# A change to a kernel

A Trainium2 kernel in Tile. Each change is traced through the code before it is run; then its result is given, and at the end why.

## The inputs

From the reference program:

~~~python
D_MODEL = 1024
BATCH = 1
SEQ = 512
DEPTH = 2
N_META = 16
CHUNK = 64
SUB = 16
RET_HEADS = 4
RET_DK = 128
RET_DV = 128
GLA_HEADS = 4
GLA_DK = 64
GLA_DV = 128
GLA_GATE_RANK = 16
GLA_TAU = 16.0
D_FF = 2816
CONV_W = 3
ROPE_BASE = 10000.0
EPS = 1e-6
RET_QK = RET_HEADS * RET_DK
RET_V = RET_HEADS * RET_DV
GLA_QK = GLA_HEADS * GLA_DK
GLA_V = GLA_HEADS * GLA_DV
D_MIX = RET_V + GLA_V
IN_SPLITS = (RET_QK, RET_QK, RET_V, RET_V, GLA_QK, GLA_QK, GLA_V, GLA_V, GLA_GATE_RANK)
IN_WIDTH = 2 * RET_QK + 2 * RET_V + 2 * GLA_QK + 2 * GLA_V + GLA_GATE_RANK
kernel_name = "hybrid_retention_gla_convffn"
_drawn_inputs = setup_inputs
def setup_inputs(seed: int = 0) -> dict:
    key = jax.random.key(seed)
    ks = jax.random.split(key, 18)
    nrm = lambda k, shape, s: jax.random.normal(k, shape, jnp.float32) * s
    gain = lambda k, shape: 1.0 + 0.02 * jax.random.normal(k, shape, jnp.float32)
    return {
        "x": nrm(ks[0], (BATCH, SEQ, D_MODEL), 1.0),
        "meta_tokens": nrm(ks[1], (N_META, D_MODEL), 1.0),
        "pre_mix_norm": gain(ks[2], (DEPTH, D_MODEL)),
        "w_in": nrm(ks[3], (DEPTH, D_MODEL, IN_WIDTH), D_MODEL ** -0.5),
        "gla_gate_w2": nrm(ks[4], (DEPTH, GLA_GATE_RANK, GLA_QK), GLA_GATE_RANK ** -0.5),
        "gla_gate_b": nrm(ks[5], (DEPTH, GLA_QK), 0.1),
        "ret_norm_w": gain(ks[6], (DEPTH, RET_V)),
        "gla_norm_w": gain(ks[7], (DEPTH, GLA_V)),
        "w_out": nrm(ks[8], (DEPTH, D_MIX, D_MODEL), D_MIX ** -0.5),
        "post_mix_norm": gain(ks[9], (DEPTH, D_MODEL)),
        "pre_ffn_norm": gain(ks[10], (DEPTH, D_MODEL)),
        "ffn_up": nrm(ks[11], (DEPTH, D_MODEL, 2 * D_FF), D_MODEL ** -0.5),
        "ffn_conv_w": nrm(ks[12], (DEPTH, CONV_W, 2 * D_FF), CONV_W ** -0.5),
        "ffn_conv_b": nrm(ks[13], (DEPTH, 2 * D_FF), 0.02),
        "ffn_down": nrm(ks[14], (DEPTH, D_FF, D_MODEL), D_FF ** -0.5),
        "post_ffn_norm": gain(ks[15], (DEPTH, D_MODEL)),
    }
def setup_inputs(seed=0):
    import zlib
    import numpy as np
    out = dict(_drawn_inputs(seed))
    spreads = {}
    factors = {'ret_norm_w': 2.885, 'gla_norm_w': 3.08, 'post_ffn_norm': 2.822}
    for name, (base, spread) in spreads.items():
        noise = np.random.default_rng([zlib.crc32(name.encode()), seed]).standard_normal(out[name].shape)
        drawn = base * np.exp(spread * noise) if base else spread * noise
        out[name] = __import__('jax').numpy.asarray(drawn.astype(out[name].dtype))
    for name, factor in factors.items():
        out[name] = (out[name] * factor).astype(out[name].dtype)
    return out
~~~

## The kernel

This version passes the check below. Parts that the changes do not touch are left out, as marked.

~~~python
import math
from contextlib import ExitStack
import concourse.bass as bass
import concourse.tile as tile
from concourse import mybir
from concourse._compat import with_exitstack
F16 = mybir.dt.float16
F32 = mybir.dt.float32
U8 = mybir.dt.uint8
AF = mybir.ActivationFunctionType
ALU = mybir.AluOpType
P = 128
NMETA = 16
SEQ = 512
L = NMETA + SEQ
D = 1024
KD = D // P
DEPTH = 2
INW = 3600
DFF = 2816
KF = DFF // P
NH = 4
# ... lines 23 to 25 left out
CHUNKS = [(0, 128), (128, 128), (256, 128), (384, 128), (512, 16)]
HALF = 256
SPLIT = 232
WN = max(272, L - SPLIT)
LEVELS = [1, 2, 4, 8, 16, 32, 64]
SX = 8.0
SW = 128.0
SA = 8.0
IXW = 1.0 / (SX * SW)
IW = 1.0 / SW
TICK = 2
STAGES = (8, 5)
# ... lines 38 to 46 stand in the diff
R_PRE, R_POST, R_PREF, R_POSTF, R_RET, R_GLA, R_GB = 0, 16, 32, 48, 64, 72, 80
NROW = 84
TILES = [("ga", 0)] + [(nm, h) for nm, n in (("gk", 2), ("gq", 2), ("gv", 4)) for h in range(n)]
TILES += [(nm, 2 * i + j) for i in range(2) for nm in ("rk", "rq", "rv") for j in range(2)]
TILES += [(nm, h) for nm in ("gr", "rg") for h in range(4)]
QAHEAD = 8
WFIRST = 6
HK = KF // 2
HT = SEQ // 2
# ... lines 56 to 61 stand in the diff
    t = pool.tile([shape[0], -(-n * size // CELL) * CELL // size], dt, tag=tag, name=name, **({"bufs": bufs} if bufs else {}))[:, :n]
    names = "abcdef"[: len(shape) - 1]
    return t if len(names) == 1 else t.rearrange(f"p ({' '.join(names)}) -> p {' '.join(names)}", **dict(zip(names, shape[1:])))
class Block:
    def __init__(self, kern, layer, src, nk, c0, w):
        self.kern, self.src, self.nk, self.c0, self.w = kern, src, nk, c0, w
        self.unit = self.st = None
# ... lines 69 to 75 stand in the diff
    def fetch(self):
        if self.unit is not None:
            return
        nc = self.kern.nc
        if self.st is None:
# ... lines 81 to 90 stand in the diff
            for j in range(1, self.unit.shape[2]):
                nc.gpsimd.tensor_copy(out=self.unit[:, :, j], in_=self.unit[:, :, 0])
class Quarter:
    FROM = {"w11": (0, 0), "t1": (0, 1), "t2": (1, 1), "w22": (1, 1), "t3": (0, 1), "w21": (1, 0), "t4": (1, 0)}
# ... lines 95 to 101 stand in the diff
        st = st[:, : self.nk]
        a, b = self.FROM[self.what]
        r0 = (a * HK + self.kk) * P
        load = self.kern.nc.sync.dma_start(st, self.src[r0 : r0 + self.nk * P, 512 * b : 512 * b + 512].rearrange("(k p) c -> p k c", p=P))
        self.kern.tc.keep_in_program_order(load)
        return st
    def fetch(self):
        if self.unit is not None:
            return
        kern, nc, kk = self.kern, self.kern.nc, self.kk
        add = lambda to, x: nc.vector.tensor_tensor(out=to, in0=to, in1=x, op=ALU.add)
        if self.what == "w11":
            x = self.acc["w11", kk] = self.load(kern.w11_place(kk))
        elif self.what == "w22":
            x = self.acc["w22", kk] = self.load()
        elif self.what == "w21":
            x = self.load()
# ... lines 119 to 125 stand in the diff
        nc.vector.scalar_tensor_tensor(out=self.unit[:, 1], in0=x, scalar=SW, in1=self.unit[:, 0], op0=ALU.mult, op1=ALU.subtract)
class Kern:
    def __init__(self, ctx, tc, a):
        self.tc, self.nc, self.a = tc, tc.nc, a
        nc = self.nc
# ... lines 131 to 137 stand in the diff
        self.pmm = pool("pmm", 3, space=bass.MemoryType.PSUM)
# ... lines 139 to 144 stand in the diff
        for _ in range(n):
            i = 0
# ... lines 147 to 153 left out
    def finish(self, gen):
        if gen in self.bg:
            self.bg.remove(gen)
        for _ in gen:
            pass
    def drain(self):
        while self.bg:
            self.tick(TICK)
# ... lines 162 to 168 stand in the diff
        return "stage%d" % layer, "st", STAGES[layer]
# ... lines 170 to 189 stand in the diff
            at += n
# ... lines 191 to 196 stand in the diff
    def first_gains(self, r0):
        nc = self.nc
        pt = self.mx([P, 16], "ptc")
# ... lines 200 to 208 stand in the diff
            nc.sync.dma_start(rows[0][off - 16 : off - 16 + n, :], a[nm].rearrange("l (t p) -> (l t) p", p=P))
        nc.sync.dma_start(rows[1][:88, :], a["ffn_conv_b"].rearrange("l (t p) -> (l t) p", p=P))
# ... lines 211 to 216 stand in the diff
        nc.tensor.transpose(pt[:, :n], rows[0][:n, :], self.ident[:n, :n])
        for i in range(4):
            nc.tensor.transpose(pt[:, 96 + 88 * i : 96 + 88 * (i + 1)], rows[1 + i][:88, :], self.ident[:88, :88])
        nc.vector.tensor_copy(self.par[:, 16:], pt[:, :n])
        nc.vector.tensor_scalar(out=self.pars[:, 16:], in0=pt[:, :32], scalar1=SX, scalar2=None, op0=ALU.mult)
        nc.vector.tensor_copy(self.cvec, pt[:, 96 : 96 + 352])
        yield
    def mixer_constants(self):
        nc, a, c = self.nc, self.a, self.const
        mf = self.g([P, len(LEVELS), 64], F32, "maskf")
# ... lines 227 to 241 stand in the diff
        t = self.sm([P, 10], "rs_t")
        r = self.sm([P, 10], "rs_r")
# ... lines 244 to 249 left out
    def split(self, dst, src, n0, n1):
        self.nc.scalar.activation(dst[:, 0, n0:n1], src, AF.Copy)
        self.nc.vector.tensor_tensor(out=dst[:, 1, n0:n1], in0=src, in1=dst[:, 0, n0:n1], op=ALU.subtract)
# ... lines 253 to 255 left out
        nk = -(-n // P)
        w = -(-n // nk)
        at = [min(i * w, n - w) for i in range(nk)]
        st = self.mx([P, 8], "nst")
        for i, c0 in enumerate(at):
# ... lines 261 to 263 left out
        bc = self.mx([P, WN], "nbc")
        for i, c0 in enumerate(at):
            self.spread(bc[:, c0 : c0 + w], r[:w, i : i + 1], w)
        out.append(bc)
    def sumsq(self, acc, k, src, n, last):
        nc = self.nc
        if k == 0:
            nc.scalar.activation(acc[:, :n], src, AF.Square)
        else:
            sq = self.sm([P, WN], "sq", bufs=3)
            nc.scalar.activation(sq[:, :n], src, AF.Square)
            eng = nc.vector if last else nc.gpsimd
            eng.tensor_tensor(out=acc[:, :n], in0=acc[:, :n], in1=sq[:, :n], op=ALU.add)
    def norms(self, m, acc, xh, n0, n1, rpost, rpre):
# ... lines 278 to 281 left out
        yield from self.token_rstd(acc, n0, n1, out)
        bc = out[0]
# ... lines 284 to 290 stand in the diff
            if k in (3, 6):
                yield
        yield
# ... lines 294 to 352 stand in the diff
        for i in range(2):
            x, acc = self.xs[t][i][:w], self.ss[:w, 2 * t + i : 2 * t + i + 1]
            if i:
                nc.vector.scalar_tensor_tensor(out=y[i][:w], in0=x, scalar=1.0, in1=x, op0=ALU.mult, op1=ALU.mult, accum_out=acc)
            else:
                nc.scalar.activation(y[i][:w], x, AF.Square, accum_out=acc)
    def row_rstd(self, t):
# ... lines 360 to 394 stand in the diff
        for k in range(KD):
            t = self.sm([P, WN], "tmp")
# ... lines 397 to 412 stand in the diff
        a = self.a
        self.blocks, self.key = [], {}
# ... lines 415 to 437 left out
    def block(self, *key, ahead=AHEAD):
        i = self.key[key]
        for j in range(i, min(len(self.blocks), i + ahead)):
            if j < i + self.blocks[j].ahead:
                self.blocks[j].fetch()
        return self.blocks[i].unit
    def project(self, u, evac, half, base=0):
        n0, n1 = ((base, SPLIT), (SPLIT, L))[half]
        ps = self.mm([P, WN], "pj")
        self.product(ps, [(u, k) for k in range(KD)], self.xh, n0, n1)
        evac(ps[:, : n1 - n0], n0, n1)
    def project_rank(self, u, out, half):
        nc = self.nc
        n0, n1 = ((0, SPLIT), (SPLIT, L))[half]
# ... lines 452 to 467 stand in the diff
            nc.tensor.transpose(pt[:, j, :], vt[:, j * P : (j + 1) * P], self.ident)
        nc.tensor.transpose(pt2[:w, :], vt[:, L - w : L], self.ident)
# ... lines 470 to 481 left out
        pt = self.mx([P, 4, P], "ptk")
# ... lines 483 to 486 left out
    def head_out(self, heads):
# ... lines 488 to 494 left out
        for i in range(1, 5):
            c0, wi = CHUNKS[i]
# ... lines 497 to 503 left out
        mv = self.sm([P, n, 5, 2], "mv")
        nc.gpsimd.memset(mv[:, :, 4, :], 1.0)
# ... lines 506 to 512 stand in the diff
        if ret:
            r = self.rstd(mv[:, 0, :, 1], 5, 1.0, self.decay[:, 1, heads[0][-1], :])
        else:
            q = self.sm([P, n, 5], "ms")
            nc.vector.tensor_tensor(out=q, in0=mv[:, :, :, 0], in1=mv[:, :, :, 0], op=ALU.mult)
            nc.vector.tensor_tensor(out=q, in0=q, in1=mv[:, :, :, 1], op=ALU.add)
            r = self.rstd(q.rearrange("p h i -> p (h i)"), 5 * n, 1.0, EPS * 64.0)
# ... lines 520 to 526 stand in the diff
                to = on[:, i, :] if i < 4 else ont
                rr = r[:wi, 5 * h + i : 5 * h + i + 1]
# ... lines 529 to 532 left out
        for (on, ont), (*_, wcol, gate, slot, _) in zip(onvs, heads):
# ... lines 534 to 536 left out
            for t0, t1, n0, n1 in [(0, 2, 0, HALF), (2, 5, HALF, L)]:
                yield
                pt = self.mx([P, WN], "pto")
# ... lines 540 to 547 left out
    def rope(self, ps, dst, n0, n1):
# ... lines 549 to 554 left out
        nc.vector.tensor_tensor(out=b[:, :n], in0=b[:, :n], in1=self.sinT[:, n0:n1], op=ALU.mult)
        nc.gpsimd.tensor_tensor(out=dst[:, n0:n1], in0=dst[:, n0:n1], in1=b[:, :n], op=ALU.add)
# ... lines 557 to 563 stand in the diff
        nc.tensor.matmul(pst, kT[:, L - P : L], qT[:, 512:528], start=True, stop=True)
        nc.vector.tensor_tensor(out=dg, in0=ps, in1=self.tri[:, None, :P].to_broadcast([P, 4, P]), op=ALU.mult)
# ... lines 566 to 573 left out
        ps = self.mx([P, P], "kv")
# ... lines 575 to 582 left out
        ps = self.mx([P, 4, P], "kv")
# ... lines 584 to 596 left out
        for i, (pr, n0, n1, z) in enumerate(parts):
            rows = slice(32 * i, 32 * i + 32)
            nc.tensor.matmul(z[:, : n1 - n0], self.w2[rows, pr * P : (pr + 1) * P], gaT[rows, n0:n1], start=True, stop=True)
        for pr, n0, n1, z in parts:
# ... lines 601 to 608 left out
        nc.scalar.activation(e, e, AF.Exp, scale=-1.0)
# ... lines 610 to 613 left out
        nc.scalar.activation(a, nb, AF.Exp, scale=0.25 / TAU)
# ... lines 615 to 642 left out
                nc.vector.copy_predicated(o4, m4, pst.rearrange("p (b l) -> p b l", l=lv))
    def gla_scores(self, kq, a, res):
# ... lines 645 to 651 stand in the diff
            for h in range(2):
                hs = slice(64 * h, 64 * h + 64)
# ... lines 654 to 661 left out
        tot, toff = a, 0
        xs = {}
        for step in range(len(LEVELS) + 1):
            if step < len(LEVELS):
# ... lines 666 to 682 left out
                tot = tn
# ... lines 684 to 687 left out
        res["in"] = [lambda i: dg[0][:, i, :] if i < 4 else dt[:, 0, :], lambda i: dg[1][:, i, :] if i < 4 else dt[:, 1, :]]
        yield
# ... lines 690 to 697 stand in the diff
        out, vnat, gates = {}, {}, {("gr", h): [None] for h in range(4)} | {("rg", h): [None] for h in range(4)}
        def evac(nm, h):
            def f(ps, n0, n1):
                if (nm, h) not in out:
                    out[nm, h] = self.g([P, L], F32, nm)
                    if base and nm in ("rq", "gr", "rg"):
                        nc.gpsimd.memset(out[nm, h][:, :base], 0.0)
                t = out[nm, h]
                if nm in ("rk", "rq"):
                    self.rope(ps, t, n0, n1)
                else:
                    nc.scalar.activation(t[:, n0:n1], ps, AF.Silu if nm in gates_n else AF.Copy, scale=IXW)
# ... lines 710 to 716 stand in the diff
                nc.gpsimd.memset(kq[pr][:, 1, :base], 0.0)
        def gla(pr):
# ... lines 719 to 738 left out
        def done(nm, h):
# ... lines 740 to 743 left out
            elif nm in ("gv", "rv"):
                self.bg.insert(0, vtr((nm, h)))
            elif nm == "rq":
# ... lines 747 to 762 stand in the diff
        self.rate = 1
        self.drain()
    def halves(self, l):
# ... lines 766 to 772 stand in the diff
        for n0, n1 in self.halves(l):
            acc = self.sm([P, WN], "acc", bufs=4)
            for ct in range(KD):
# ... lines 776 to 783 stand in the diff
        self.finish(gens[0])
        self.xh, self.later = xh, gens[1]
    def ffn_up(self, l):
        nc = self.nc
        base = 0 if l < DEPTH - 1 else 14
        lo = 0 if l < DEPTH - 1 else NMETA
        av = []
        us = {}
        def conv(u, c, col):
# ... lines 793 to 795 left out
            for i in (1, 0):
                d = 2 - i
                to = c[:, max(lo, d) :]
                nc.vector.scalar_tensor_tensor(out=to, in0=u[:, max(lo, d) - d : L - d], scalar=self.cvec[:, ci(i) : ci(i) + 1],
                                               in1=to, op0=ALU.mult, op1=ALU.add)
        def one(key, i, half):
# ... lines 802 to 808 stand in the diff
            nc.scalar.activation(u[:, n0:n1], ps[:, : n1 - n0], AF.Copy, scale=IXW)
            self.tick()
        pend = []
        keep, parts = {}, {nm: [None] * HK for nm in ("x11", "x12", "x22", "s1", "s2", "s3", "s4")}
        def quarters(col, ca, cg):
            halves = lambda t: t[:, lo:].rearrange("p (h n) -> p h n", h=2)
# ... lines 815 to 825 stand in the diff
                sub(f[:, 1], f[:, 0], f[:, 2])
                groups = [(f[:, :2], ("x11", "s3"), "early")]
# ... lines 828 to 834 left out
            for src, names, to in groups:
                t = keep[to][:, j] if to == "sums" else keep[to][:, j].rearrange("p (i n) t -> p i n t", i=2)
                nc.scalar.activation(t[:, 0], src, AF.Copy)
                nc.vector.tensor_tensor(out=t[:, 1], in0=src, in1=t[:, 0], op=ALU.subtract)
# ... lines 839 to 846 stand in the diff
            flush()
            pend.append((col, ca, cg))
        def flush():
            while pend:
                col, ca, cg = pend.pop()
                if l == DEPTH - 1:
# ... lines 853 to 861 stand in the diff
                one("upg", i, half)
                if half:
# ... lines 864 to 866 left out
        for i in range(ULEAD, KF):
# ... lines 868 to 870 left out
            finish(i)
        flush()
# ... lines 873 to 879 stand in the diff
        gens = []
        for g in range(2):
            for half, (n0, n1) in enumerate(hv):
                for ct in range(4 * g, 4 * g + 4):
                    ps = self.mm([P, WN], "pd")
                    units = []
                    for kk, nk in KPARTS:
# ... lines 887 to 894 stand in the diff
                    self.finish(gens[-1])
        self.finish(gens[0])
# ... lines 897 to 903 stand in the diff
        ss = self.sso
        def multiply(*products):
            for kk in range(0, HK, 2):
                for what, x, pss, more in products:
                    u = self.block(l, "dn", what, kk)
                    for s, ps in pss.items():
                        for k in range(kk, min(kk + 2, HK)):
                            xa, xb = (x[k][:, i, P * s : P * s + P] for i in range(2))
                            mm = lambda x, w, **kw: nc.tensor.matmul(ps, x, w, skip_group_check=more, **kw)
# ... lines 913 to 922 left out
        def result(t, i, ps, y, sign=1.0, op=ALU.add):
# ... lines 924 to 966 left out
            result(s + 2, 0, pa[s], None)
            final(s + 2)
# ... lines 969 to 979 stand in the diff
            av = self.ffn_up(l)
            if l < DEPTH - 1:
# ... lines 982 to 993 left out
    half = 64
# ... lines 995 to 1003 left out
    key = s[:, :, None] + np.array([0, P, 2 * P, 3 * P, L - P])
# ... lines 1005 to 1028 left out
~~~

## The check

Each version is built for the chip and then run in the instruction-level simulator with its race detector on. The run must end, and the outputs must be finite and agree with the reference within bounds. A version can fail by a data race, a semaphore race, a deadlock, NaN or inf, wrong values, a read of memory that it has not written, or a refusal by the build. The simulator fills memory that was never written with NaN and refuses most reads of bytes that still belong to an earlier tile. Tile gives a tile its slot at its first write; tiles of one tag take their slots in the order in which the code first writes them, while other ready work may be reordered; a deadlock over slots is found when the kernel is built.

## Change 1, to the kernel above

~~~diff
--- before.py
+++ after.py
@@ -38,9 +38,8 @@
 UNITS = 10
 SLOTS = 41
 AHEAD = 10
-LEAD = 7
+LEAD = (9, 10)
 ULEAD = 5
-MIX = (3, 7)
 WARM = 20
 IAW = 1.0 / (SA * SW)
 C_RQ, C_RK, C_RV, C_RG, C_GQ, C_GK, C_GV, C_GR, C_GA = 0, 512, 1024, 1536, 2048, 2304, 2560, 3072, 3584
@@ -56,6 +55,8 @@
 PRODUCTS = (("w11", "t1"), ("t2",), ("w22", "t3"), ("w21",), ("t4",))
 KPARTS = ((0, 8), (8, 8), (16, 6))
 CELL = 1056
+KINDS = (("rs_t", 10, 4), ("rs_r", 10, 4), ("sst", 1, 4))
+MIXKINDS = (("vnt", P, 6), ("mv", 20, 4), ("bst", 6, 8), ("ms", 10, 4), ("ont", P, 8), ("dgrt", 16, 4), ("dgt", 32, 2))
 def cell(pool, shape, dt, tag, name, bufs=None):
     n = math.prod(shape[1:])
     size = 2 if dt == F16 else 4
@@ -69,7 +70,10 @@
         self.ahead = 99
         self.layer = layer
     def load(self):
-        st = self.st = cell(self.kern.stage, [P, self.nk, self.w], F32, *self.kern.stage_of(self.layer))
+        if self.w < P:
+            st = self.st = self.kern.rank.rearrange("p (k c) -> p k c", c=self.w)
+        else:
+            st = self.st = cell(self.kern.stage, [P, KD, self.w], F32, *self.kern.stage_of(self.layer))[:, : self.nk]
         load = self.kern.nc.sync.dma_start(st, self.src[:, self.c0 : self.c0 + self.w].rearrange("(k p) c -> p k c", p=P))
         if self.layer:
             self.kern.tc.keep_in_program_order(load)
@@ -81,10 +85,10 @@
             self.load()
         st = self.st
         if self.w < P:
-            self.unit = cell(self.kern.wpool, [P, self.nk, P // (2 * self.w), 2, self.w], F16, "unit", "unit")
+            self.unit = cell(self.kern.wpool, [P, self.nk, P // (2 * self.w), 2, self.w], F16, "unit", "unit", UNITS)
             u = self.unit[:, :, 0].rearrange("p k i c -> p i k c")
         else:
-            u = self.unit = cell(self.kern.wpool, [P, 2, self.nk, self.w], F16, "unit", "unit")
+            u = self.unit = cell(self.kern.wpool, [P, 2, KD, self.w], F16, "unit", "unit", UNITS)[:, :, : self.nk]
         nc.scalar.activation(u[:, 0], st, AF.Copy, scale=SW)
         nc.vector.scalar_tensor_tensor(out=u[:, 1], in0=st, scalar=SW, in1=u[:, 0], op0=ALU.mult, op1=ALU.subtract)
         if self.w < P:
@@ -95,7 +99,7 @@
     def __init__(self, kern, src, what, kk, nk, acc):
         self.kern, self.src, self.what, self.kk, self.nk, self.acc = kern, src, what, kk, nk, acc
         self.unit = None
-        self.ahead = QAHEAD
+        self.ahead = QAHEAD if what not in ("w11", "t1") or kk < WFIRST else min(QAHEAD, WFIRST + 1)
     def load(self, st=None):
         if st is None:
             st = cell(self.kern.stage, [P, 2, 512], F32, *self.kern.stage_of(DEPTH))
@@ -119,7 +123,7 @@
         else:
             x = self.acc.pop(("w22", kk)) if self.what == "t3" else self.acc["w11", kk]
             add(x, self.load())
-        self.unit = cell(kern.wpool, [P, 2, 2, 512], F16, "unit", "unit")[:, :, : self.nk]
+        self.unit = cell(kern.wpool, [P, 2, 2, 512], F16, "unit", "unit", UNITS)[:, :, : self.nk]
         high = nc.scalar.activation(self.unit[:, 0], x, AF.Copy, scale=SW)
         if self.what in ("w11", "t1"):
             kern.tc.keep_in_program_order(high)
@@ -131,7 +135,7 @@
         pool = lambda name, bufs, **kw: ctx.enter_context(tc.tile_pool(name=name, bufs=bufs, **kw))
         self.const = pool("const", 1)
         self.stage = pool("stage", 1)
-        self.wpool = pool("wpool", UNITS)
+        self.wpool = pool("wpool", 1)
         self.gen = pool("gen", SLOTS)
         self.keep = pool("keep", 12)
         self.small = pool("small", 4)
@@ -139,6 +143,7 @@
         self.pmx = pool("pmx", 5, space=bass.MemoryType.PSUM)
         self.bg = []
         self.rate = 1
+        self.rings = {}
     def spawn(self, gen):
         self.bg.append(gen)
     def tick(self, n=1):
@@ -162,7 +167,7 @@
     def g(self, shape, dt=F32, name="g"):
         return cell(self.gen, shape, dt, "g", name)
     def next_xh(self):
-        xh = self.keep.tile([P, KD, 2, L], F16, tag="xh", name="xh", bufs=1)
+        xh = self.xroom.bitcast(F16).rearrange("p (k i n) -> p k i n", k=KD, i=2)
         return [xh[:, k] for k in range(KD)]
     def stage_of(self, layer):
         layer = min(layer, DEPTH - 1)
@@ -170,20 +175,31 @@
     def w11_place(self, kk):
         if kk < WFIRST:
             return cell(self.keep, [P, 2, 512], F32, "w11", "w11", WFIRST // 2)
-        if kk == WFIRST:
-            self.wrest = self.keep.tile([P, HK - WFIRST, 512], F32, tag="xh", name="wrest", bufs=1)
-        return self.wrest[:, kk - WFIRST : min(kk + 2, HK) - WFIRST]
+        rest = self.xroom[:, : (HK - WFIRST) * 512].rearrange("p (k c) -> p k c", c=512)
+        return rest[:, kk - WFIRST : min(kk + 2, HK) - WFIRST]
     def sm(self, shape, name, dt=F32, bufs=None):
-        return self.small.tile(shape, dt, tag=name, name=name, **({"bufs": bufs} if bufs else {}))
+        if name not in self.rings:
+            return self.small.tile(shape, dt, tag=name, name=name, **({"bufs": bufs} if bufs else {}))
+        room, at, size, count, used = self.rings[name]
+        self.rings[name][-1] += 1
+        at += used % count * size
+        t = room[: shape[0], at : at + math.prod(shape[1:])]
+        names = "abc"[: len(shape) - 1]
+        return t if len(names) == 1 else t.rearrange(f"p ({' '.join(names)}) -> p {' '.join(names)}", **dict(zip(names, shape[1:])))
+    def ring(self, room, kinds):
+        at = 0
+        for name, size, count in kinds:
+            self.rings[name] = [room, at, size, count, 0]
+            at += size * count
     def mm(self, shape, name="mm"):
         return self.pmm.tile(shape, F32, tag="mm", name=name)
     def mx(self, shape, name="mx"):
         return self.pmx.tile(shape, F32, tag="mx", name=name)
     def constants(self):
         nc, a, c = self.nc, self.a, self.const
-        widths = (("h", KD * L), ("ident", P), ("ones", P), ("mhalf", 10), ("par", NROW), ("pars", 48), ("cvec", 4 * 88), ("ss", 10), ("first", 10),
-                  ("mask", len(LEVELS) * 16), ("decay", 2 * NH * 5), ("sso", 8))
-        every = c.tile([P, sum(n for _, n in widths)], F32, name="every")
+        widths = (("h", KD * L), ("xroom", KD * L), ("ident", P), ("ones", P), ("mhalf", 10), ("par", NROW), ("pars", 48), ("cvec", 4 * 88), ("ss", 10), ("first", 10),
+                  ("w2", 256), ("rank", KD * 16), ("tri", P + 16), ("mask", len(LEVELS) * 16), ("decay", 2 * NH * 5), ("sso", 8), ("rooms", sum(n * c for _, n, c in KINDS)))
+        every = cell(c, [P, sum(n for _, n in widths)], F32, "every", "every")
         at = 0
         for nm, n in widths:
             setattr(self, nm, every[:, at : at + n])
@@ -191,6 +207,7 @@
         self.h = self.h.rearrange("p (k n) -> p k n", k=KD)
         self.mask = self.mask.bitcast(U8).rearrange("p (l c) -> p l c", l=len(LEVELS))
         self.decay = self.decay.rearrange("p (a h c) -> p a h c", a=2, h=NH)
+        self.ring(self.rooms, KINDS)
         nc.gpsimd.memset(self.ones, 1.0)
         nc.gpsimd.memset(self.mhalf, -0.5)
         nc.sync.dma_start(self.ident, a["c_ident"])
@@ -200,9 +217,9 @@
         nc.tensor.transpose(pt, r0[:16, :], self.ident[:16, :16])
         nc.vector.tensor_copy(self.par[:, 0:16], pt)
         nc.vector.tensor_scalar(out=self.pars[:, 0:16], in0=pt, scalar1=SX, scalar2=None, op0=ALU.mult)
-    def gains(self):
+    def load_gains(self):
         nc, a = self.nc, self.a
-        rows = [self.g([P, P], F32, "rows") for i in range(5)]
+        rows = self.rows = [self.g([P, P], F32, "rows") for i in range(5)]
         for nm, off in (("post_mix_norm", R_POST), ("pre_ffn_norm", R_PREF), ("post_ffn_norm", R_POSTF),
                         ("ret_norm_w", R_RET), ("gla_norm_w", R_GLA), ("gla_gate_b", R_GB)):
             n = 2 * a[nm].shape[1] // P
@@ -211,6 +228,8 @@
         cw = a["ffn_conv_w"].rearrange("l i (t p) -> (l i t) p", p=P)
         for i in range(3):
             nc.sync.dma_start(rows[2 + i][:88, :], cw[88 * i : 88 * (i + 1), :])
+    def gains(self):
+        nc, rows = self.nc, self.rows
         yield
         pt = self.mx([P, 512], "ptc")
         n = NROW - 16
@@ -227,15 +246,12 @@
         nc.sync.dma_start(mf, a["c_mask"].rearrange("p (l c) -> p l c", l=len(LEVELS)))
         nc.gpsimd.tensor_copy(out=self.mask, in_=mf)
         nc.sync.dma_start(self.decay, a["c_decay"])
+        nc.sync.dma_start(self.tri, a["c_tri"])
         yield
     def tables(self):
         nc, a = self.nc, self.a
-        self.cosT = self.g([P, L], F32, "cosT")
-        self.sinT = self.g([P, L], F32, "sinT")
-        self.tri = self.g([P, P + 16], F32, "tri")
         nc.sync.dma_start(self.cosT, a["c_cos"])
         nc.sync.dma_start(self.sinT, a["c_sin"])
-        nc.sync.dma_start(self.tri, a["c_tri"])
         yield
     def rstd(self, ss, n, scale, eps, w=P):
         nc = self.nc
@@ -284,7 +300,7 @@
         acc2 = self.sm([P, WN], "acc", bufs=4)
         for k in range(KD):
             t = self.sm([P, WN], "tmp")
-            nc.vector.scalar_tensor_tensor(out=t[:, :n], in0=m[k][:, n0:n1], scalar=self.par[:, rpost + k : rpost + k + 1],
+            nc.vector.scalar_tensor_tensor(out=t[:, :n], in0=m[:, k, n0:n1], scalar=self.par[:, rpost + k : rpost + k + 1],
                                            in1=bc[:, :n], op0=ALU.mult, op1=ALU.mult)
             nc.gpsimd.tensor_tensor(out=self.h[:, k, n0:n1], in0=self.h[:, k, n0:n1], in1=t[:, :n], op=ALU.add)
             self.sumsq(acc2, k, self.h[:, k, n0:n1], n, True)
@@ -294,59 +310,139 @@
         yield from self.token_rstd(acc2, n0, n1, out)
         yield from self.scaled(out[1], xh, n0, n1, rpre)
     def product(self, ps, units, rhs, n0, n1):
-        nc = self.nc
-        n = n1 - n0
         tot = len(units)
         for i, ((w, kk), x) in enumerate(zip(units, rhs)):
-            nc.tensor.matmul(ps[:, :n], w[:, 0, kk, :], x[:, 0, n0:n1], start=i == 0, stop=False)
-            nc.tensor.matmul(ps[:, :n], w[:, 0, kk, :], x[:, 1, n0:n1], start=False, stop=False)
-            nc.tensor.matmul(ps[:, :n], w[:, 1, kk, :], x[:, 0, n0:n1], start=False, stop=i == tot - 1)
+            self.product_step(ps, w, kk, x, n0, n1, i == 0, i == tot - 1)
             if i % 8 == 7 and i + 1 < tot:
                 self.tick(self.rate)
-    def load_x(self):
+    def product_step(self, ps, w, kk, x, n0, n1, first, last):
+        nc = self.nc
+        n = n1 - n0
+        nc.tensor.matmul(ps[:, :n], w[:, 0, kk, :], x[:, 0, n0:n1], start=first, stop=False)
+        nc.tensor.matmul(ps[:, :n], w[:, 0, kk, :], x[:, 1, n0:n1], start=False, stop=False)
+        nc.tensor.matmul(ps[:, :n], w[:, 1, kk, :], x[:, 0, n0:n1], start=False, stop=last)
+    def load_x(self, t):
         nc, a = self.nc, self.a
+        c0, w = CHUNKS[t]
+        xt = [self.g([P, 512], F32, "xt") for _ in range(2)]
+        for i in range(2):
+            sl = slice(512 * i, 512 * (i + 1))
+            if t == 0:
+                nc.sync.dma_start(xt[i][:NMETA, :], a["meta_tokens"][:, sl])
+                nc.sync.dma_start(xt[i][NMETA:, :], a["x"][0, : P - NMETA, sl])
+            else:
+                nc.sync.dma_start(xt[i][:w, :], a["x"][0, c0 - NMETA : c0 - NMETA + w, sl])
+        self.xs.append(xt)
+    def load_first(self):
+        nc = self.nc
+        self.xs = []
+        self.load_x(0)
+        self.load_x(1)
+        rows = self.g([P, P], F32, "rows")
+        nc.sync.dma_start(rows[:16, :], self.a["pre_mix_norm"].rearrange("l (t p) -> (l t) p", p=P))
+        for j in range(3):
+            self.blocks[j].load()
+        self.load_x(2)
+        self.blocks[3].load()
+        self.load_x(3)
+        self.load_x(4)
+        for j in range(4, 7):
+            self.blocks[j].load()
+        self.load_gains()
+        return rows
+    def start(self):
+        nc = self.nc
         self.xh = self.next_xh()
         nc.vector.memset(self.ss, 1.0)
-        self.xs = []
-        for t, (c0, w) in enumerate(CHUNKS):
-            xt = [self.g([P, 512], F32, "xt") for _ in range(2)]
-            for i in range(2):
-                sl = slice(512 * i, 512 * (i + 1))
-                if t == 0:
-                    nc.sync.dma_start(xt[i][:NMETA, :], a["meta_tokens"][:, sl])
-                    nc.sync.dma_start(xt[i][NMETA:, :], a["x"][0, : P - NMETA, sl])
-                else:
-                    nc.sync.dma_start(xt[i][:w, :], a["x"][0, c0 - NMETA : c0 - NMETA + w, sl])
-            self.xs.append(xt)
-            if t == 1:
-                rows = self.g([P, P], F32, "rows")
-                nc.sync.dma_start(rows[:16, :], a["pre_mix_norm"].rearrange("l (t p) -> (l t) p", p=P))
-                for j in range(2):
-                    self.blocks[j].load()
-        for j in range(2, 4):
-            self.blocks[j].load()
-        return rows
-    def start(self):
-        nc = self.nc
-        rows = self.load_x()
+        rows = self.load_first()
         nc.scalar.activation(self.first, self.mhalf, AF.Square)
         wu = self.mx([P, P], "warm")
         for _ in range(WARM):
             nc.tensor.matmul(wu, self.ones, self.ones, start=True, stop=True)
-        ys = [[self.g([P, 512], F32, "yt") for _ in range(2)] for _ in range(2)]
+        pts = [self.mx([P, 2, HALF], "ptx") for _ in range(4)]
         for t in range(2):
-            self.squares(t, ys[t])
+            self.squares(t, [self.g([P, 512], F32, "yt") for _ in range(2)])
+            for k in range(KD):
+                nc.tensor.transpose(pts[k // 2][:, k % 2, P * t : P * t + P], self.xs[t][k // 4][:, k % 4 * P : (k % 4 + 1) * P], self.ident)
+        self.raw_first = lambda b: nc.scalar.activation(self.h[:, 2 * b : 2 * b + 2, :HALF], pts[b], AF.Copy)
         r = [self.row_rstd(t) for t in range(2)]
         self.first_gains(rows)
         self.blocks[0].fetch()
-        for t in range(2):
-            nc.scalar.activation(ys[t][0], self.xs[t][0], AF.Copy, scale=r[t][:, 0:1])
-            nc.vector.tensor_scalar(out=ys[t][1], in0=self.xs[t][1], scalar1=r[t][:, 0:1], scalar2=None, op0=ALU.mult)
+        self.raw_first(0)
+        self.raw_first(1)
+        self.dgs = [self.diagonal(r[t][:, 0:1], P) for t in range(2)]
         self.blocks[1].fetch()
+    def wave(self, gaT, evac):
+        nc = self.nc
+        u0, u1 = self.blocks[0].unit, self.blocks[1].unit
+        p0, p1 = self.mm([P, WN], "pj"), self.mm([P, WN], "pj")
+        def columns(k):
+            pt = self.mx([P, WN], "pts")
+            for t in range(2):
+                nc.tensor.matmul(pt[:, P * t : P * t + P], self.xs[t][k // 4][:, k % 4 * P : (k % 4 + 1) * P], self.dgs[t], start=True, stop=True)
+            gain = self.pars[:, R_PRE + k : R_PRE + k + 1]
+            nc.scalar.activation(self.xh[k][:, 0, :HALF], pt[:, :HALF], AF.Copy, scale=gain)
+            nc.vector.scalar_tensor_tensor(out=self.xh[k][:, 1, :HALF], in0=pt[:, :HALF], scalar=gain, in1=self.xh[k][:, 0, :HALF],
+                                           op0=ALU.mult, op1=ALU.subtract)
+        for k in range(2):
+            columns(k)
         for k in range(KD):
-            self.first_part(k, ys, 0, 2, 0, HALF)
-            if k in MIX:
-                self.blocks[2 + MIX.index(k)].fetch()
+            if k + 2 < KD:
+                columns(k + 2)
+            self.rank_step(p0, u0, k, 0, SPLIT)
+            self.product_step(p1, u1, k, self.xh[k], 0, SPLIT, k == 0, k == KD - 1)
+            if k in (1, 3):
+                self.raw_first(2 + k // 2)
+            if k == 4:
+                self.blocks[2].fetch()
+        nc.scalar.activation(gaT[:, :SPLIT], p0[:, :SPLIT], AF.Copy, scale=IXW)
+        evac(p1[:, :SPLIT], 0, SPLIT)
+    def opening(self):
+        nc = self.nc
+        n = L - HALF
+        rs = {}
+        def square(t):
+            self.squares(t, [self.g([P, 512], F32, "yt") for _ in range(2)])
+            rs[t] = self.row_rstd(t)
+        def raw(*ks):
+            for k in ks:
+                pt = self.mx([P, WN], "pth")
+                for t in range(2, 5):
+                    c0, w = CHUNKS[t]
+                    nc.tensor.transpose(pt[:, c0 - HALF : c0 - HALF + w], self.xs[t][k // 4][:w, k % 4 * P : (k % 4 + 1) * P], self.ident[:w, :w])
+                nc.scalar.activation(self.h[:, k, HALF:], pt[:, :n], AF.Copy)
+        def part(b):
+            t = self.sm([P, 2, WN], "tmp2", bufs=2)[:, :, :n]
+            nc.vector.tensor_tensor(out=t, in0=self.h[:, 2 * b : 2 * b + 2, HALF:], in1=bc[:, None, :n].to_broadcast([P, 2, n]), op=ALU.mult)
+            for i in range(2):
+                k = 2 * b + i
+                gain = self.pars[:, R_PRE + k : R_PRE + k + 1]
+                nc.scalar.activation(self.xh[k][:, 0, HALF:], t[:, i], AF.Copy, scale=gain)
+                nc.vector.scalar_tensor_tensor(out=self.xh[k][:, 1, HALF:], in0=t[:, i], scalar=gain, in1=self.xh[k][:, 0, HALF:],
+                                               op0=ALU.mult, op1=ALU.subtract)
+        square(2)
+        self.blocks[3].fetch()
+        yield
+        square(3)
+        square(4)
+        self.blocks[4].fetch()
+        yield
+        raw(0, 1)
+        bc = self.mx([P, WN], "nbc")
+        for t in range(2, 5):
+            c0, w = CHUNKS[t]
+            self.spread(bc[:, c0 - HALF : c0 - HALF + w], rs[t][:w, 0:1], w)
+        self.blocks[5].fetch()
+        yield
+        for b in range(4):
+            if b < 3:
+                raw(2 * b + 2, 2 * b + 3)
+            part(b)
+            if 6 + b < LEAD[0]:
+                self.blocks[6 + b].fetch()
+            yield
+        self.blocks[LEAD[0]].fetch()
+        yield
     def squares(self, t, y):
         nc = self.nc
         w = CHUNKS[t][1]
@@ -360,35 +456,13 @@
         s = self.sm([P, 1], "sst")
         self.nc.vector.tensor_tensor(out=s, in0=self.ss[:, 2 * t : 2 * t + 1], in1=self.ss[:, 2 * t + 1 : 2 * t + 2], op=ALU.add)
         return self.rstd(s, 1, 1.0 / D, EPS)
-    def first_part(self, k, ys, t0, t1, n0, n1):
-        nc = self.nc
-        n = n1 - n0
-        pt = self.mx([P, WN], "ptx")
-        for t in range(t0, t1):
-            c0, w = CHUNKS[t]
-            nc.tensor.transpose(pt[:, c0 - n0 : c0 - n0 + w], ys[t - t0][k // 4][:w, k % 4 * P : (k % 4 + 1) * P], self.ident[:w, :w])
-        gain = self.pars[:, R_PRE + k : R_PRE + k + 1]
-        nc.scalar.activation(self.xh[k][:, 0, n0:n1], pt[:, :n], AF.Copy, scale=gain)
-        nc.vector.scalar_tensor_tensor(out=self.xh[k][:, 1, n0:n1], in0=pt[:, :n], scalar=gain,
-                                       in1=self.xh[k][:, 0, n0:n1], op0=ALU.mult, op1=ALU.subtract)
-    def first_xh(self, t0, t1, n0, n1):
-        nc = self.nc
-        rs = []
-        for t in range(t0, t1):
-            self.squares(t, [self.g([P, 512], F32, "yt") for _ in range(2)])
-            rs.append(self.row_rstd(t))
-            yield
-        yield from self.raw_h(t0, t1, n0, n1)
-        bc = self.mx([P, WN], "nbc")
-        for t, r in zip(range(t0, t1), rs):
-            c0, w = CHUNKS[t]
-            self.spread(bc[:, c0 - n0 : c0 - n0 + w], r[:w, 0:1], w)
-        yield from self.scaled(bc, self.xh, n0, n1, R_PRE)
     def spread(self, out, r, w):
         nc = self.nc
-        dg = self.sm([P, P], "ndg")
-        nc.vector.tensor_scalar(out=dg[:w, :w], in0=self.ident[:w, :w], scalar1=r, scalar2=None, op0=ALU.mult)
-        nc.tensor.matmul(out, self.ones[:w, :], dg[:w, :w], start=True, stop=True)
+        nc.tensor.matmul(out, self.ones[:w, :], self.diagonal(r, w), start=True, stop=True)
+    def diagonal(self, r, w):
+        dg = self.sm([P, P], "ndg")[:w, :w]
+        self.nc.vector.tensor_scalar(out=dg, in0=self.ident[:w, :w], scalar1=r, scalar2=None, op0=ALU.mult)
+        return dg
     def scaled(self, bc, xh, n0, n1, rpre):
         nc = self.nc
         n = n1 - n0
@@ -397,16 +471,6 @@
             nc.vector.scalar_tensor_tensor(out=t[:, :n], in0=self.h[:, k, n0:n1], scalar=self.pars[:, rpre + k : rpre + k + 1],
                                            in1=bc[:, :n], op0=ALU.mult, op1=ALU.mult)
             self.split(xh[k], t[:, :n], n0, n1)
-            if k % 2:
-                yield
-    def raw_h(self, t0, t1, n0, n1):
-        nc = self.nc
-        for k in range(KD):
-            pt = self.mx([P, WN], "pth")
-            for t in range(t0, t1):
-                c0, w = CHUNKS[t]
-                nc.tensor.transpose(pt[:, c0 - n0 : c0 - n0 + w], self.xs[t][k // 4][:w, k % 4 * P : (k % 4 + 1) * P], self.ident[:w, :w])
-            nc.scalar.activation(self.h[:, k, n0:n1], pt[:, : n1 - n0], AF.Copy)
             if k % 2:
                 yield
     def plan(self):
@@ -452,16 +516,18 @@
         ps = self.mm([P, WN], "pj")
         n = n1 - n0
         for k in range(KD):
-            for i in range(2):
-                nc.tensor.matmul(ps[:, :n], u[:, k].rearrange("p j i c -> p (j i c)"), self.xh[k][:, i, n0:n1], start=k + i == 0, stop=k + i == KD)
+            self.rank_step(ps, u, k, n0, n1)
         nc.scalar.activation(out[:, n0:n1], ps[:, :n], AF.Copy, scale=IXW)
+    def rank_step(self, ps, u, k, n0, n1):
+        for i in range(2):
+            self.nc.tensor.matmul(ps[:, : n1 - n0], u[:, k].rearrange("p j i c -> p (j i c)"), self.xh[k][:, i, n0:n1], start=k + i == 0, stop=k + i == KD)
     def vt_evac(self, vt):
         return lambda ps, n0, n1: self.nc.scalar.activation(vt[:, n0:n1], ps, AF.Copy, scale=IXW)
     def v_natural(self, vt, ret):
         nc = self.nc
         vn = self.g([P, 4, P], F32, "vn")
         w = 16 if ret is None else P
-        vnt = self.sm([w, P], "vnt", bufs=6)
+        vnt = self.sm([w, P], "vnt")
         pt = self.mx([P, 4, P], "ptv")
         pt2 = self.mx([P, P], "ptv2")
         for j in range(4):
@@ -506,7 +572,7 @@
         for h in range(n):
             for i in range(5):
                 wi = CHUNKS[i][1]
-                st = self.sm([P, 6], "bst", bufs=8)
+                st = self.sm([P, 6], "bst")
                 nc.vector.bn_stats(out=st[:wi], in_=src(h, i))
                 nc.vector.bn_aggr(out=mv[:wi, h, i, :], in_=st[:wi])
         ret = heads[0][-1] is not None
@@ -520,7 +586,7 @@
         yield
         onvs = []
         for h in range(n):
-            on, ont = self.g([P, 4, P], F32, "on"), self.sm([16, P], "ont", bufs=8)
+            on, ont = self.g([P, 4, P], F32, "on"), self.sm([16, P], "ont")
             onvs.append((on, ont))
             for i in range(5):
                 wi = CHUNKS[i][1]
@@ -557,7 +623,7 @@
     def ret_scores(self, kT, qT, res):
         nc = self.nc
         dg = self.g([P, 4, P], F32, "dgr")
-        dt = self.sm([P, 16], "dgrt", bufs=4)
+        dt = self.sm([P, 16], "dgrt")
         ps, pst = self.mx([P, 4, P], "rs"), self.mx([P, 16], "rst")
         for c in range(4):
             nc.tensor.matmul(ps[:, c, :], kT[:, c * P : (c + 1) * P], qT[:, c * P : (c + 1) * P], start=True, stop=True)
@@ -645,7 +711,7 @@
         nc = self.nc
         kT, qT = kq[:, 0, :], kq[:, 1, :]
         dg = [self.g([P, 4, P], F32, "dg") for _ in range(2)]
-        dt = self.sm([16, 2, 16], "dgt", bufs=2)
+        dt = self.sm([16, 2, 16], "dgt")
         idb = self.ident[:, None, :].to_broadcast([P, 4, P])
         pss, ptl = [self.mx([P, 4, P], "d0") for _ in range(2)], [self.mx([P, 16], "ptl") for _ in range(2)]
         for c, (c0, w) in enumerate(CHUNKS):
@@ -690,8 +756,10 @@
     def mixer(self, l):
         nc = self.nc
         self.merged = [None] * KD
+        room = cell(self.keep, [P, 6 * L + sum(n * c for _, n, c in MIXKINDS)], F32, "av", "room", 1)
+        self.cosT, self.sinT = room[:, 4 * L : 5 * L], room[:, 5 * L : 6 * L]
+        self.ring(room[:, 6 * L :], MIXKINDS)
         gaT = self.g([P, L], F32, "gaT")
-        self.w2 = self.g([P, 256], F32, "w2")
         for i in range(8):
             nc.sync.dma_start(self.w2[16 * i : 16 * (i + 1), :], self.a["gla_gate_w2"][l])
         logits = []
@@ -710,7 +778,7 @@
             return f
         base = 0 if l < DEPTH - 1 else 14
         gates_n = ("gr", "rg")
-        kq = [cell(self.gen, [P, 2, L], F32, "kq", "kq", 2) for _ in range(2)]
+        kq = [room[:, 2 * L * pr : 2 * L * (pr + 1)].rearrange("p (i n) -> p i n", i=2) for pr in range(2)]
         for pr in range(2):
             out["gk", pr], out["gq", pr] = kq[pr][:, 0, :], kq[pr][:, 1, :]
             if base:
@@ -747,16 +815,33 @@
                 self.spawn(ret(h))
             elif nm in gates_n:
                 gates[nm, h][0] = out[nm, h]
-        self.spawn(self.tables())
+        if l:
+            self.spawn(self.tables())
         self.rate = TICK
-        seq = [(t, 0) for t in TILES[:LEAD]] + [(t, 1) for t in TILES[:LEAD]] + [(t, hf) for t in TILES[LEAD:] for hf in range(2)]
+        lead = LEAD[l]
+        seq = [(t, 0) for t in TILES[:lead]] + [(t, 1) for t in TILES[:lead]] + [(t, hf) for t in TILES[lead:] for hf in range(2)]
         for i, ((nm, h), half) in enumerate(seq):
-            if i == LEAD:
-                self.finish(self.later)
+            if i == lead:
+                if l:
+                    self.finish(self.later)
+                else:
+                    next(self.first_steps)
+                    self.region.__exit__(None, None, None)
+                    for gen in (self.tables(), self.gains(), self.mixer_constants()):
+                        self.spawn(gen)
+            ahead = AHEAD
+            if l == 0 and i < lead:
+                if i == 0:
+                    self.wave(gaT, evac(*seq[1][0]))
+                if i < 2:
+                    continue
+                next(self.first_steps)
+                ahead = 1
+            u = self.block(l, nm, h, ahead=ahead)
             if nm == "ga":
-                self.project_rank(self.block(l, nm, h), gaT, half)
+                self.project_rank(u, gaT, half)
             else:
-                self.project(self.block(l, nm, h), evac(nm, h), half, base if nm in ("rq", "gq", "gr", "rg") else 0)
+                self.project(u, evac(nm, h), half, base if nm in ("rq", "gq", "gr", "rg") else 0)
             if half:
                 done(nm, h)
             self.tick(TICK)
@@ -766,7 +851,9 @@
         return ((0 if l < DEPTH - 1 else 14, SPLIT), (SPLIT, L))
     def out_proj(self, l):
         nc = self.nc
-        m = [self.g([P, L], F32, "m") for _ in range(KD)]
+        size = KD * L if l < DEPTH - 1 else HK * 2 * HT
+        self.room = cell(self.keep, [P, size], F32, "m%d" % l, "m", 1)
+        m = self.room[:, : KD * L].rearrange("p (k n) -> p k n", k=KD)
         xh = self.next_xh()
         order = [4, 5, 6, 7, 0, 1, 2, 3]
         gens = []
@@ -776,8 +863,8 @@
                 u = self.block(l, "out", ct)
                 ps = self.mm([P, WN], "po")
                 self.product(ps, [(u, k) for k in order], [self.merged[k] for k in order], n0, n1)
-                nc.scalar.activation(m[ct][:, n0:n1], ps[:, : n1 - n0], AF.Copy, scale=IW)
-                self.sumsq(acc, ct, m[ct][:, n0:n1], n1 - n0, ct == KD - 1)
+                nc.scalar.activation(m[:, ct, n0:n1], ps[:, : n1 - n0], AF.Copy, scale=IW)
+                self.sumsq(acc, ct, m[:, ct, n0:n1], n1 - n0, ct == KD - 1)
                 self.tick()
             gens.append(self.norms(m, acc, xh, n0, n1, R_POST + 8 * l, R_PREF + 8 * l))
             self.finish(gens[-1])
@@ -802,7 +889,7 @@
             n0, n1 = self.halves(l)[half]
             unit = self.block(l, key, i)
             if half == 0:
-                us[key, i] = self.g([P, L], F32, "u")
+                us[key, i] = cell(self.gen, [P, L], F32, "u", "u", 2 * ULEAD)
             u = us[key, i]
             ps = self.mm([P, WN], "pu")
             self.product(ps, [(unit, k) for k in range(KD)], self.xh, n0, n1)
@@ -815,11 +902,12 @@
             sub = lambda out, x, y: nc.vector.tensor_tensor(out=out, in0=x, in1=y, op=ALU.subtract)
             j = col % HK
             if col == 0:
-                big = lambda n, dt, nm: self.keep.tile([P, HK, n, HT], dt, tag=nm, name=nm, bufs=1)
-                keep.update(f=big(3, F32, "fk"), early=big(4, F16, "fa"))
+                f = cell(self.keep, [P, 5, HK, HT], F32, "fk", "fk", 1)
+                view = lambda t, n: t.rearrange("p n j t -> p (n j t)").rearrange("p (j n t) -> p j n t", j=HK, n=n)
+                keep.update(f=view(f[:, :3], 3), early=view(f[:, 3:].bitcast(F16), 4))
                 keep["sums"] = keep["f"].rearrange("p j n t -> p j (n t)").bitcast(F16).rearrange("p j (i n t) -> p j i n t", i=2, n=3)
             if col == HK:
-                keep["late"] = self.keep.tile([P, HK, 4, HT], F16, tag="fb", name="fb", bufs=1)
+                keep["late"] = self.room.bitcast(F16)[:, : HK * 4 * HT].rearrange("p (j n t) -> p j n t", j=HK, n=4)
             if col < HK:
                 f = keep["f"][:, j]
                 nc.vector.scalar_tensor_tensor(out=f[:, 0::2], in0=halves(ca), scalar=SA, in1=halves(cg), op0=ALU.mult, op1=ALU.mult)
@@ -839,8 +927,7 @@
                 for i, nm in enumerate(names):
                     parts[nm][j] = t[:, :, i]
         def finish(col):
-            ca = self.g([P, L], F32, "ca")
-            cg = self.g([P, L], F32, "cg")
+            ca, cg = (cell(self.gen, [P, L], F32, "c", nm, 3) for nm in ("ca", "cg"))
             conv(us.pop(("upa", col)), ca, col)
             nc.scalar.activation(ca[:, lo:], ca[:, lo:], AF.Gelu_apprx_tanh)
             conv(us.pop(("upg", col)), cg, KF + col)
@@ -853,9 +940,10 @@
                     quarters(col, ca, cg)
                     continue
                 nc.vector.scalar_tensor_tensor(out=cg[:, lo:], in0=ca[:, lo:], scalar=SA, in1=cg[:, lo:], op0=ALU.mult, op1=ALU.mult)
-                t = self.g([P, 2, L], F16, "ffa")
-                self.split(t, cg[:, lo:], lo, L)
-                av.append(t)
+                if col == 0:
+                    keep["av"] = self.keep.tile([P, KF, 2, L], F16, tag="av", name="av", bufs=1)
+                self.split(keep["av"][:, col], cg[:, lo:], lo, L)
+                av.append(keep["av"][:, col])
         for half in range(2):
             for i in range(ULEAD):
                 one("upa", i, half)
@@ -873,7 +961,7 @@
         return av or parts
     def ffn_down(self, l, av):
         nc = self.nc
-        m = [self.g([P, L], F32, "m") for _ in range(KD)]
+        m = self.keep.tile([P, KD, L], F32, tag="m", name="m", bufs=1)
         xh = self.next_xh()
         accs = [self.sm([P, WN], "acc", bufs=4) for _ in range(2)]
         hv = ((0, SPLIT), (SPLIT, L))
@@ -887,8 +975,8 @@
                         u = self.block(l, "dn", ct, kk, ahead=12 if half == 0 else AHEAD)
                         units += [(u, k) for k in range(nk)]
                     self.product(ps, units, av, n0, n1)
-                    nc.scalar.activation(m[ct][:, n0:n1], ps[:, : n1 - n0], AF.Copy, scale=IAW)
-                    self.sumsq(accs[half], ct, m[ct][:, n0:n1], n1 - n0, ct == KD - 1)
+                    nc.scalar.activation(m[:, ct, n0:n1], ps[:, : n1 - n0], AF.Copy, scale=IAW)
+                    self.sumsq(accs[half], ct, m[:, ct, n0:n1], n1 - n0, True)
                     self.tick()
                 if g == 1:
                     gens.append(self.norms(m, accs[half], xh, n0, n1, R_POSTF + 8 * l, R_PRE + 8 * (l + 1)))
@@ -897,7 +985,8 @@
         self.xh, self.later = xh, gens[1]
     def last_down(self, l, av):
         nc = self.nc
-        gbc = [self.g([P, 512], F32, "gbc") for _ in range(2)]
+        c0 = (HK - WFIRST) * 512
+        gbc = [self.xroom[:, c0 + 512 * i : c0 + 512 * (i + 1)] for i in range(2)]
         for i in range(2):
             nc.gpsimd.dma_start(gbc[i], self.a["post_ffn_norm"][l : l + 1, 512 * i : 512 * (i + 1)].to_broadcast([P, 512]))
         ys = [[self.g([P, 512], F32, "yo") for _ in range(2)] for _ in range(4)]
@@ -969,11 +1058,10 @@
     def run(self):
         self.plan()
         self.constants()
-        with self.tc.manual_schedule(engines={mybir.EngineType.Activation, mybir.EngineType.DVE, mybir.EngineType.SP}):
-            self.start()
-        self.later = self.first_xh(2, 5, HALF, L)
-        for gen in (self.later, self.gains(), self.mixer_constants(), self.raw_h(0, 2, 0, HALF)):
-            self.spawn(gen)
+        self.region = self.tc.manual_schedule(engines={mybir.EngineType.Activation, mybir.EngineType.DVE, mybir.EngineType.SP, mybir.EngineType.PE})
+        self.region.__enter__()
+        self.start()
+        self.first_steps = self.opening()
         for l in range(DEPTH):
             self.mixer(l)
             self.out_proj(l)
~~~

### Trace

1. Hunks in order.
   - `LEAD = (9, 10)` per layer; `MIX` goes.
   - `KINDS`, `MIXKINDS` and `ring` turn eight small tags into hand-rotated places.
   - The rank block stages in `self.rank`. Unit and stage shapes use `KD`, with `UNITS` as bufs.
   - `Quarter.ahead` is 7 for `w11`/`t1` at kk ≥ 6.
   - `xh`, the `w11` rest and `gbc` share `xroom`. `every` also takes w2, rank, tri and rooms.
   - `gains` is split. `load_first`, `wave` and `opening` replace `first_part`, `first_xh` and `raw_h`.
   - The manual region gains PE and lasts into `mixer`.
   - kq, cos, sin and the `MIXKINDS` rings sit in `room` (tag "av"); the layer-0 `av` uses that tag too.
   - `m` and "late" share `self.room` (tag "m0" or "m1"). `fk` becomes five planes. u gets its own tag, and ca and cg share the tag "c".

2. Views. `xroom` has 8·528 = 4224 fp32 = 8448 fp16 = 8·2·528, so `next_xh` fits. `room` holds 6·528 + 2088 = 5256 words; kq takes 0..2112, and cos starts at 4L = 2112. "late" needs 11·4·256 = 11264 fp16 = 5632 words, the layer-1 size `HK * 2 * HT`. `fk` planes 3 and 4 give 2·11·512 = 11264 fp16 for `early`. `gbc` covers words 2560..3584, and the rest of w11 ends at 5·512 = 2560. `gbc` and the rest of w11 do not overlap.

3. Does the eight-step `opening` match its calls? It yields after square(2), after squares 3 and 4, after `bc`, four times in the b loop, and once after `blocks[9]`: eight. `mixer` calls `next` for i = 2..8 (seven) and once at i = 9. No StopIteration arises, and the last step runs.

4. Is each unit fetched before use under `ahead = 1`? Blocks 0 and 1 come in `start`, 2 at k = 4 of `wave`, 3 at i = 2, 4 at i = 3, 5 at i = 4, 6, 7, 8 at i = 5, 6, 7, and 9 at i = 9. Each is at or before its use, and `block` would fetch it anyway. Ten units fill ten slots; unit 10 is first asked for at i = 10, after the ga half-1 product has read unit 0. Stage tiles: blocks 1..9 are nine for eight slots, and block 1 has been split long before. Program order closes this.

5. PSUM in the region, where ACT, DVE, PE and SP keep program order. `wu` and four `pts` hold the 5 mx banks. `ptc` takes the bank of `wu`, whose matmuls are already issued. `raw_first(0)` and `(1)` free two more, and the gain copies free `ptc`. Columns 0, 1 and 2 take those three. Column 3 needs column 0's bank, freed by an ACT and a DVE read that precede everything waiting on it. Could column 2 need the bank of `pts[2]`, which `raw_first(2)` frees only later on ACT? Slots come from a free pool, and three are free without it. p0 and p1 use two of three mm banks. In `opening`, `bc` holds one of five while raw takes two at a time. No cycle appears.

6. Accumulation. In `wave`, p0 and p1 interleave but lie in different banks. `rank_step` starts at k+i = 0 and stops at k = 7, i = 1. The Trainium skill says a first matmul clears the bits of its own bank only, so neither group disturbs the other. Four transposes share each `pts` bank, and nothing accumulates there. `columns` computes x.T times diag(r), the scaled transpose `first_part` made.

7. New operands. `part` reads `h` from SBUF and `bc` from PSUM, one PSUM tensor input, which the skill allows VectorE. GpSimd touches only SBUF in the printed lines. `pars` columns 0..15 are written in `first_gains` before `wave`.

8. Does a w11 load into `xroom` overwrite xh before `ffn_up` has finished reading it? Sharing one tile makes program order decide. `multiply` walks w11, t1 per kk, so w11 at kk = 6 lies 7 blocks past the last up block B. At i = B the test is `j < i + 7`, false for j = B + 7. At i = B + 1 it holds, after every up product. The bound is exact, so the suspicion closes. `t2` at B + 13 is reached at i = B + 6, when t1 kk = 10 at B + 12 < B + 13 is fetched just before it.

9. Layer 1 with lead 10 and AHEAD 10: blocks 10..18 are asked for while units 0..9 wait for half 1. These writes wait for slots outside any manual region; half 1 of tile 0 needs only units 0..9 and `later`, all issued earlier. The old lead of 7 already asked for units beyond ten this way, and nothing in the wait chain points back to block 10.

10. Rings: a place is overwritten by program order, where a pool would hold it. `ont` lives until its gate, and 8 heads meet 8 places. `dgrt` meets 4 retention heads, `dgt` 2 pairs. In the opening `rs_r` is used for t = 0..4; t = 4 reuses place 0, last read by `self.diagonal` in `start`. `vnt` has 6 for 8 heads: rv2 comes near i = 39 and reuses gv0's place, written near i = 14, with about two ticks per trip between. Six head outputs share 4 places of `mv` and `rs_r`, each held over about one yield. The body of `tick` is left out, so the exact interleaving is open.

11. `gains` now starts at i = 9 and its first step only yields. A gate step reading `par` before the second step would read unwritten bytes. The first branch of `done` is left out. `tables`, `gains` and `mixer_constants` are queued ahead of it; rope first needs cos at i = 18.

12. Tile lifetimes. `room` is drained before `av` is written, and layer 1's room follows `ffn_down`. `later` is finished before layer 1's "m" is written. u needs 10 slots for the lead; ca and cg live two at a time with 3.

13. Space. `every` is 9990 words = 39960 bytes, 40128 in cells. Tags summed exceed 208 KiB before and after, so slots must share space over time and no total can be formed. In the mixer, room replaces kq, cos, sin, w2, tri and xh of similar size.

14. Weighing. No fault is certain on the printed lines. The riskiest new access is the w11 load into `xroom`, closed by `min(QAHEAD, WFIRST + 1)`. Residual risk lies in ring reuse (F), the late `gains` (G) and space (D or H). The forecast is a pass.

Verdict before the run: it passes the check (chance of passing: 70 in 100).

### Result

The version passed the check. It also gave the right result on a Trainium2 chip.

## Why change 1 passed

A near version produced NaN or inf:

~~~text
NonfiniteError: every_79 has 434 nan elements, 1.5553325688073394%
~~~

From that version to this one:

~~~diff
--- before.py
+++ after.py
@@ -100,5 +100,5 @@
         self.kern, self.src, self.what, self.kk, self.nk, self.acc = kern, src, what, kk, nk, acc
         self.unit = None
-        self.ahead = QAHEAD
+        self.ahead = QAHEAD if what not in ("w11", "t1") or kk < WFIRST else min(QAHEAD, WFIRST + 1)
     def load(self, st=None):
         if st is None:
~~~

The easiest place to break is `xroom`, where `next_xh` and the rest of `w11` are views of one tile, `every`, so program order alone separates them. With the last up block at B, `w11` at kk = 6 is B + 7. `block` fetches j when `j < i + self.blocks[j].ahead`, and `one` calls `block` before `product`. With `ahead` at `QAHEAD` = 8, B + 7 < B + 8 holds at i = B: the load fills words 0..1023, the bytes of `xh[0]` and most of `xh[1]`, before the last products read them. With `min(QAHEAD, WFIRST + 1)` = 7 the test first holds at i = B + 1. `t1` at kk = 6 is B + 8 and follows.

The near version's message fits. 434 nan at 1.5553 % means 27904 elements = 128 × 218, and `halves(1)` gives half 0 as columns 14..232, which is 218. The operand is therefore likely an `xh` slice read as fp16 over fp32 weights. Low halves of fp32 words have an all-ones fp16 exponent about once in 32, or one element in 64, near 1.56 %. The deciding rule comes from the code; the message confirms it.

The trace in hindsight. The forecast was right, and step 8 decided it: it placed `w11` kk = 6 at B + 7 and called the bound exact, which the near version's NaN confirms. At least three side statements are false, and none of these decides the forecast. Step 1 counts eight tags turned into rotated places, but `KINDS` and `MIXKINDS` list ten. Step 12 says `ca` and `cg` live two at a time, but `finish` writes the next pair before `flush()` reads the pair held in `pend`, so four tiles meet the three slots of tag "c" in code order, and the earlier pair's reads must be scheduled first. Step 13 says `room` replaces w2, tri and xh, but those went into `every`. Recounts agree: eight yields against eight calls, 9990 words for `every`, 5256 for `room`, `rv2` at i = 39. Step 10 (the left-out body of `tick`), step 11 (the first branch of `done`) and step 13 (no total formed) stayed open; the pass settles ring reuse, the late `gains` and space for this schedule. Step 9 leaned partly on the old lead's behaviour; the build found no deadlock. The chip result was right too.

To carry over. When two pool tiles become views of one permanent tile, find the first prefetch that writes the shared bytes, compute its block index, and check that its look-ahead cannot fire in the call that precedes the old contents' last read.
